# A change to a kernel

A Trainium2 kernel in Tile for eight cores. Each change is traced through the code before it is run; then its result is given, and at the end why.

## The inputs

From the reference program:

~~~python
D_MODEL = 1024
BATCH = 1
SEQ = 1024
DEPTH = 1
GLA_HEADS = 4
GLA_V = D_MODEL // 2
GLA_DV = GLA_V // GLA_HEADS
GLA_DK = GLA_DV // 2
GLA_QK = GLA_HEADS * GLA_DK
GLA_GATE_RANK = 16
GLA_GATE_NORMALIZER = 16.0
HGRN_HEADS = 4
HGRN_V = D_MODEL - GLA_V
HGRN_DV = HGRN_V // HGRN_HEADS
HGRN_DK = 128
HGRN_K = HGRN_HEADS * HGRN_DK
MIX_WIDTH = GLA_V + HGRN_V
CHUNK = 64
D_FF = 4 * D_MODEL
N_MOD = 6
EPS = 1e-6
IN_SPLITS = (GLA_QK, GLA_QK, GLA_V, GLA_GATE_RANK, GLA_V,
             HGRN_K, HGRN_K, HGRN_V, HGRN_V)
IN_WIDTH = sum(IN_SPLITS)
IN_OFFSETS = [int(o) for o in np.cumsum(IN_SPLITS)[:-1]]
kernel_name = "hymba_style_gla_hgrn2_adaln_layer"
_drawn_inputs = setup_float32
def setup_float32(seed: int = 0) -> dict:
    key = jax.random.key(0)
    ks = jax.random.split(key, 14)
    nrm = jax.random.normal
    f32 = jnp.float32
    return {
        "x": nrm(ks[0], (BATCH, SEQ, D_MODEL), f32),
        "c": nrm(ks[1], (BATCH, D_MODEL), f32),
        "w_ada": nrm(ks[2], (DEPTH, D_MODEL, N_MOD * D_MODEL), f32) * (D_MODEL ** -0.5),
        "b_ada": nrm(ks[3], (DEPTH, N_MOD * D_MODEL), f32) * 0.02,
        "w_in": nrm(ks[4], (DEPTH, D_MODEL, IN_WIDTH), f32) * (D_MODEL ** -0.5),
        "gla_gate_w2": nrm(ks[5], (DEPTH, GLA_GATE_RANK, GLA_QK), f32) * (GLA_GATE_RANK ** -0.5),
        "gla_gate_b2": nrm(ks[6], (DEPTH, GLA_QK), f32) * 0.02,
        "gla_norm_g": 1.0 + 0.02 * nrm(ks[7], (DEPTH, GLA_DV), f32),
        "hgrn_lb_logits": nrm(ks[8], (DEPTH + 1, HGRN_K), f32) * 0.1,
        "hgrn_norm_g": 1.0 + 0.02 * nrm(ks[9], (DEPTH, HGRN_DV), f32),
        "w_out": nrm(ks[10], (DEPTH, MIX_WIDTH, D_MODEL), f32) * (MIX_WIDTH ** -0.5),
        "w_mlp1": nrm(ks[11], (DEPTH, D_MODEL, D_FF), f32) * (D_MODEL ** -0.5),
        "w_mlp2": nrm(ks[12], (DEPTH, D_FF, D_MODEL), f32) * (D_FF ** -0.5),
        "final_norm_g": 1.0 + 0.02 * nrm(ks[13], (D_MODEL,), f32),
    }
def setup_float32(seed=0):
    import zlib
    import numpy as np
    out = dict(_drawn_inputs(seed))
    spreads = {}
    factors = {'gla_gate_b2': 8.0,
     'gla_norm_g': 8.0,
     'hgrn_lb_logits': 8.0,
     'hgrn_norm_g': 8.0,
     'final_norm_g': 2.838}
    for name, (base, spread) in spreads.items():
        noise = np.random.default_rng([zlib.crc32(name.encode()), seed]).standard_normal(out[name].shape)
        drawn = base * np.exp(spread * noise) if base else spread * noise
        out[name] = __import__('jax').numpy.asarray(drawn.astype(out[name].dtype))
    for name, factor in factors.items():
        out[name] = (out[name] * factor).astype(out[name].dtype)
    return out
def setup_inputs():
    return {k: jnp.asarray(v).astype(jnp.bfloat16) for k, v in setup_float32(0).items()}
~~~

## The kernel

This version passes the check below. Lines that stand in the diff are not repeated here, as marked.

~~~python
import ml_dtypes
import numpy as np
import concourse.bass as bass
import concourse.tile as tile
from concourse import mybir
from concourse.expressions import smax, smin
from contextlib import ExitStack
F32 = mybir.dt.float32
BF16 = mybir.dt.bfloat16
ACT = mybir.ActivationFunctionType
ALU = mybir.AluOpType
AX = mybir.AxisListType
ENG = mybir.EngineType
ALL = ("core_a", "core_b", "hbm")
GROUPS = [list(range(8))]
EPS = 1e-6
def input_shard_spec():
    return {
        "c": (None, ALL),
        "w_ada": (None, ALL, None),
    }
def _core_table():
    tab = np.zeros((8, 128, 8), np.float32)
    for r in range(8):
        h = float(r >= 4)
        g = 1.0 - h
        tab[r, :, 0] = h
        tab[r, :, 1] = g
        tab[r, :, 2] = -1.0 if g else 1.0
        tab[r, :, 3] = -g
        tab[r, :, 4] = 0.5 if h else 0.0
        if g:
            tab[r, :64, 4] = 0.125
        tab[r, :, 5] = 0.5 * h
        tab[r, :, 6] = 1.0 if h else 1.0 / 16.0
        tab[r, :, 7] = -tab[r, :, 6]
    return tab
def kernel(tc, ins, outs):
    nc = tc.nc
    out = outs[0]
    x, c, w_ada, b_ada = ins["x"], ins["c"], ins["w_ada"], ins["b_ada"]
    w_in, w2g, b2g = ins["w_in"], ins["gla_gate_w2"], ins["gla_gate_b2"]
    w_out, w_m1, w_m2 = ins["w_out"], ins["w_mlp1"], ins["w_mlp2"]
    core_tab = nc.inline_tensor(_core_table(), name="core_tab")
    mask_np = np.zeros((128, 64), np.float32)
    for s in range(128):
        mask_np[s, s % 64:] = 1.0
    cst_np = np.concatenate([np.eye(128, dtype=np.float32), mask_np], axis=1).astype(ml_dtypes.bfloat16)
    cst_d = nc.inline_tensor(cst_np, name="cst")
    pid = nc.partition_id(engines=[ENG.SP, ENG.Pool])
    mx = smax(pid - 4, 0)
    g = smin(smax(pid - 3, 0), 1)
    hd = pid - g * 4
    def at(v, hi):
        return nc.s_assert_within(v, 0, hi)
    with ExitStack() as st:
        per = st.enter_context(tc.tile_pool(name="per", bufs=1))
        psA = st.enter_context(tc.tile_pool(name="psA", bufs=1, space=bass.MemoryType.PSUM))
        early = per
        def bank(nm, tag, dt=F32):
            return psA.tile([128, 512 if dt == F32 else 1024], dt, name=nm, tag=tag)
        def ptile(sh, dt, nm, **kw):
            return per.tile(list(sh), dt, name=nm, **kw)
# ... lines 64 to 139 stand in the diff
            load(wo[:, i * 2:i * 2 + 2, :], w_out[0, i * 256:(i + 1) * 256, :].rearrange("(k p) f -> p k f", p=128))
        w1 = []
        for i in range(16):
# ... lines 143 to 245 stand in the diff
        def proj_v(h, tag):
# ... lines 247 to 296 stand in the diff
            nc.vector.tensor_copy(mids[:, 1 + h * 8:9 + h * 8].unsqueeze(2), mid)
            RHO[h] = sb("rho", h, F32, (128, 8))
            lo = 1 - h
            nc.vector.tensor_tensor(RHO[h][:, lo:8], mids[:, 1 + h * 8 + lo:9 + h * 8], mids[:, h * 8 + lo:8 + h * 8], ALU.subtract)
# ... lines 301 to 317 stand in the diff
        def q_fin(h):
            nc.vector.tensor_tensor(QR[h][:], QR[h][:], EP[h][:], ALU.mult)
        def v_evac(h):
            V[h] = sb("v", h, BF16, (128, 4, 128))
            nc.scalar.copy(V[h][:], vp[h][:].rearrange("p (r c) -> p r c", c=128))
# ... lines 323 to 350 stand in the diff
                up[h].append(uv)
# ... lines 352 to 369 stand in the diff
                nc.tensor.matmul(op[h][:, i * 128:i * 128 + 128], V[h][:, i, :], scz[h][:, i, :], start=(i == 0), stop=False)
        def inter(h):
            for n in range(8):
                if TT[h][n] is not None:
                    nc.tensor.matmul(op[h][:, n * 64:n * 64 + 64], TT[h][n][:], QR[h][:, n * 64:n * 64 + 64], start=False, stop=(n == 7))
        SQ = [None, None]
        def norm_a(h):
# ... lines 377 to 389 stand in the diff
                mT[h][:], U[h][:].rearrange("p (s f) -> p s f", s=8), remote_sem=cc.sems[2 + h], rearrange="R p S f -> S p R f")
            cc.wait_inc(cc.sems[2 + h], inc, acquire=[mT[h][:]])
        mod1 = ptile([128, 32], F32, "mod1")
# ... lines 393 to 504 stand in the diff
                w = w1[q * 4 + j // 2]
                for k in range(8):
                    nc.tensor.matmul(pv[:, j, :], w[:, k, (j % 2) * 128:(j % 2 + 1) * 128], h2T[h][:, k, :], start=(k == 0), stop=(k == 7))
            ur = ptile([128, 8, 64], BF16, f"ur{h}{q}", tag="ur", bufs=2)
            nc.scalar.activation(ur[:], pv, ACT.Relu)
            nc.vector.tensor_tensor(uT[:, q * 8:q * 8 + 8, rs], ur[:], ur[:], ALU.mult)
        out_half(0)
        mlp1(0, 0)
        out_half(1)
        every = ptile([128, 8, 1024], BF16, "every", tag="wo")
        cc2 = cx.enter_context(tc.collective(replica_groups=GROUPS, shared_outs=[every[:]], sems=1))
        for q in range(1, 4):
            mlp1(0, q)
            mlp1(1, q - 1)
        mlp1(1, 3)
        w2 = []
        for i in range(16):
            t = ptile([128, 2, 1024], BF16, f"w2_{i}", tag=f"ring{i}")
            load(t[:], w_m2[0, i * 256:(i + 1) * 256, :].rearrange("(k p) f -> p k f", p=128))
            w2.append(t)
        yv = [bank(f"y2{b}", f"p{b}")[:, 0:256].rearrange("p (m c) -> p m c", m=2) for b in range(4)]
        def mlp2(j, m):
            nc.tensor.matmul(yv[m // 2][:, m % 2, :], w2[j // 2][:, j % 2, m * 128:(m + 1) * 128], uT[:, j, :],
                             start=(j == 0 and m % 2 == 0), stop=(j == 31 and m % 2 == 1))
        for j in range(28):
# ... lines 530 to 537 stand in the diff
        def fin_pe(b):
            for m in (2 * b, 2 * b + 1):
                nc.tensor.matmul(ssf[:, 0:1], sq2[:, m, :], ones[:, 0:1], start=(m == 0), stop=(m == 7))
                nc.tensor.transpose(pfv[:, m, :], xg[:, m, :], ident)
        for b in range(4):
            for m in (2 * b, 2 * b + 1):
                for j in range(28, 32):
                    mlp2(j, m)
            for m in (2 * b, 2 * b + 1):
                nc.vector.scalar_tensor_tensor(x2T[:, m, :], yv[b][:, m % 2, :], mod1[:, 24 + m:25 + m], x1T[:, m, :], ALU.mult, ALU.add)
                nc.vector.tensor_scalar(xg[:, m, :], x2T[:, m, :], bad[:, 48 + m:49 + m], None, op0=ALU.mult)
            nc.scalar.activation(sq2[:, 2 * b:2 * b + 2, :], x2T[:, 2 * b:2 * b + 2, :], ACT.Square)
            if b >= 2:
                fin_pe(b - 2)
        fin_pe(2)
        fin_pe(3)
# ... lines 554 to 560 stand in the diff
        cc2.wait_inc(cc2.sems[0], inc, acquire=[every[:]])
        cx.close()
        for h in range(2):
            nc.sync.dma_start(
                out=out[0, h * 512:(h + 1) * 512, :].rearrange("(r j) f -> j r f", j=64), in_=every[h * 64:(h + 1) * 64, :, :])
        ms.close()
~~~

## The check

Each version is built for the chip and then run in the instruction-level simulator with its race detector on. The run must end, and the outputs must be finite and agree with the reference within bounds. A version can fail by a data race, a semaphore race, a deadlock, NaN or inf, wrong values, a read of memory that it has not written, or a refusal by the build. The simulator fills memory that was never written with NaN and refuses most reads of bytes that still belong to an earlier tile. Tile gives a tile its slot at its first write; tiles of one tag take their slots in the order in which the code first writes them, while other ready work may be reordered; a deadlock over slots is found when the kernel is built. The race detector takes semaphore waits and drains, with what follows from them, as order. Queue order serves between TensorE's matmuls and transposes, except in the row-tile case below; on another engine it does not order a compute instruction's write after an earlier compute instruction's read, whatever the distance. It also counts as data races, when nothing orders them, two engines on one PSUM bank and 32-partition quadrant, reads included; two matmuls from different row tiles of one tiling mode into one bank and quadrant; and two Pool instructions in which different Q7 cores both read or both write the same 16 partitions, the cores being counted from each operand's start partition. A wait on an engine's compute instruction covers its earlier compute instructions. Most reads of SBUF or PSUM bytes last written under another tensor's name are refused, padding included.

## Change 1, to the kernel above

~~~diff
--- before.py
+++ after.py
@@ -64,76 +64,171 @@
         mg0 = ptile([128, 8, 16], F32, "mg0")
         mg1 = ptile([128, 8, 32], F32, "mg1")
         mT = [ptile([128, 8, 64], BF16, f"mT{h}") for h in range(2)]
+        xT = [ptile([128, 8, 8, 64], BF16, f"xT{h}", tag=f"xT{h}") for h in range(2)]
         ms = ExitStack()
         ms.enter_context(tc.manual_schedule(engines={ENG.PE, ENG.Activation, ENG.DVE, ENG.SP}))
         cx = ExitStack()
         cc = cx.enter_context(tc.collective(
-            replica_groups=GROUPS, shared_outs=[mg0[:], mg1[:], mT[0][:], mT[1][:]], sems=4))
+            replica_groups=GROUPS, shared_outs=[mg0[:], mg1[:], mT[0][:], mT[1][:], xT[0][:], xT[1][:]], sems=6))
         big = []
+        def after(i, j, why):
+            tc.add_manual_dep(
+                i.ins, j.ins.name,
+                mybir.DependencyInfo(mybir.DependencyClass.Sync, mybir.DependencyReason.DATA), reason=why)
         def load(dst, src, depth=3):
             i = nc.sync.dma_start(out=dst, in_=src)
             big.append(i)
             if len(big) > depth:
-                tc.add_manual_dep(
-                    i.ins, big[-1 - depth].ins.name,
-                    mybir.DependencyInfo(mybir.DependencyClass.Sync, mybir.DependencyReason.DATA),
-                    reason="limit the loads in flight")
+                after(i, big[-1 - depth], "limit the loads in flight")
             return i
         def wcols(off, n):
             return w_in[0, :, bass.ds(at(off, 3600 - n), n)].rearrange("(k p) f -> p k f", p=128)
+        xo = ptile([128, 1024], BF16, "xo")
+        nc.sync.dma_start(out=xo[0:64, :], in_=x[0, bass.ds(at(pid * 64, 448), 64), :])
+        nc.sync.dma_start(out=xo[64:128, :], in_=x[0, bass.ds(at(pid * 64 + 512, 960), 64), :])
         c_t = ptile([128, 1], BF16, "c_t")
-        nc.sync.dma_start(out=c_t[:], in_=c[0, :].rearrange("(p o) -> p o", o=1))
+        nc.scalar.dma_start(out=c_t[:], in_=c[0, :].rearrange("(p o) -> p o", o=1))
         wa0 = ptile([128, 2048], BF16, "wa0", tag="wa0")
-        nc.sync.dma_start(out=wa0[:], in_=w_ada[0, :, 0:2048])
+        nc.scalar.dma_start(out=wa0[:], in_=w_ada[0, :, 0:2048])
         cst = ptile([128, 192], BF16, "cst")
         nc.scalar.dma_start(out=cst[:], in_=cst_d[:, :])
         ident, mask = cst[:, 0:128], cst[:, 128:192]
         bada_t = ptile([56, 128], BF16, "bada_t")
         nc.scalar.dma_start(out=bada_t[0:48, :], in_=b_ada[0, :].rearrange("(j p) -> j p", p=128))
         nc.scalar.dma_start(out=bada_t[48:56, :], in_=ins["final_norm_g"][:].rearrange("(j p) -> j p", p=128))
+        wlr = ptile([128, 8, 16], BF16, "wlr")
+        nc.sync.dma_start(out=wlr[:], in_=w_in[0, :, 1024:1040].rearrange("(k p) f -> p k f", p=128))
         tab = ptile([128, 8], F32, "tab")
         nc.gpsimd.dma_start(out=tab[:], in_=core_tab[bass.ds(pid, 1), :, :].rearrange("o p f -> (o p) f"))
-        wlr = ptile([128, 8, 16], BF16, "wlr")
-        nc.gpsimd.dma_start(out=wlr[:], in_=w_in[0, :, 1024:1040].rearrange("(k p) f -> p k f", p=128))
         w2t = ptile([16, 128], BF16, "w2t")
         b2t = ptile([1, 128], BF16, "b2t")
         nc.gpsimd.memset(w2t[:], 0.0)
         nc.gpsimd.memset(b2t[:], 0.0)
         nc.gpsimd.dma_start(out=w2t[:, 0:64], in_=w2g[0, :, bass.ds(at(hd * 64, 192), 64)])
         nc.gpsimd.dma_start(out=b2t[:, 0:64], in_=b2g[:, bass.ds(at(hd * 64, 192), 64)])
-        lbl = ptile([128, 2], BF16, "lbl")
-        ng = ptile([128, 2], BF16, "ng")
-        for i in range(2):
-            nc.gpsimd.dma_start(
-                out=lbl[:, i:i + 1],
-                in_=ins["hgrn_lb_logits"][i, bass.ds(at(hd * 128, 384), 128)].rearrange("(p o) -> p o", o=1))
-        nc.gpsimd.dma_start(out=ng[:, 0:1], in_=ins["gla_norm_g"][0, :].rearrange("(p o) -> p o", o=1))
-        nc.gpsimd.dma_start(out=ng[:, 1:2], in_=ins["hgrn_norm_g"][0, :].rearrange("(p o) -> p o", o=1))
         wz = ptile([128, 8, 128], BF16, "wz")
         wq = ptile([128, 8, 128], BF16, "wq")
         wv = ptile([128, 8, 128], BF16, "wv")
         wg = ptile([128, 8, 128], BF16, "wg")
-        xt = []
-        def load_x(r):
-            t = ptile([128, 1024], BF16, f"xt{r}", tag=f"x{r}")
-            nc.sync.dma_start(out=t[:], in_=x[0, r * 128:(r + 1) * 128, :])
-            xt.append(t)
-        for r in range(4):
-            load_x(r)
-        load(wz[:], wcols(pid * 128 + 1552, 128), depth=8)
-        for r in range(4, 8):
-            load_x(r)
-        load(wq[:, :, 0:64], wcols(pid * 64 + mx * 64 + g * 1296, 64), depth=8)
-        load(wq[:, :, 64:128], wcols(pid * 64 + mx * 64 + g * 1104 + 256, 64), depth=8)
-        load(wv[:], wcols(pid * 128 + g * 1552 + 512, 128))
+        nc.sync.dma_start(out=wz[:], in_=wcols(pid * 128 + 1552, 128))
+        nc.sync.dma_start(out=wq[:, :, 0:64], in_=wcols(pid * 64 + mx * 64 + g * 1296, 64))
+        nc.sync.dma_start(out=wq[:, :, 64:128], in_=wcols(pid * 64 + mx * 64 + g * 1104 + 256, 64))
+        lbl = ptile([128, 2], BF16, "lbl")
+        ng = ptile([128, 2], BF16, "ng")
+        for i in range(2):
+            nc.sync.dma_start(
+                out=lbl[:, i:i + 1],
+                in_=ins["hgrn_lb_logits"][i, bass.ds(at(hd * 128, 384), 128)].rearrange("(p o) -> p o", o=1))
+        nc.sync.dma_start(out=ng[:, 0:1], in_=ins["gla_norm_g"][0, :].rearrange("(p o) -> p o", o=1))
+        nc.sync.dma_start(out=ng[:, 1:2], in_=ins["hgrn_norm_g"][0, :].rearrange("(p o) -> p o", o=1))
+        flagH, flagG = tab[:, 0:1], tab[:, 1:2]
+        ones = ptile([128, 128], BF16, "ones")
+        nc.vector.memset(ones[:], 1.0)
+        ones1 = ptile([1, 512], BF16, "ones1")
+        nc.vector.memset(ones1[:], 1.0)
+        epsc = ptile([128, 1], F32, "epsc")
+        nc.vector.memset(epsc[:], EPS)
+        scz = []
+        for h in range(2):
+            z = ptile([128, 4, 128], BF16, f"scz{h}")
+            nc.vector.memset(z[:], 0.0)
+            scz.append(z)
+        warm = ptile([128, 512], BF16, "warm")
+        nc.vector.memset(warm[:], 1.0)
+        nc.scalar.preload_act_table_set("natural_log_exp_and_others")
+        xs = ptile([128, 2], F32, "xs")
+        sj = ptile([128, 1024], BF16, "sj")
+        ct = ptile([128, 1], F32, "ct")
+        nc.scalar.activation(ct[:], c_t[:], ACT.Exp, scale=-1.0)
+        nc.scalar.activation(sj[:, 0:512], xo[:, 0:512], ACT.Square, accum_out=xs[:, 0:1])
+        nc.vector.tensor_scalar(ct[:], ct[:], 1.0, None, op0=ALU.add)
+        nc.vector.reciprocal(ct[:], ct[:])
+        cs = ptile([128, 1], BF16, "cs")
+        nc.vector.tensor_tensor(cs[:], c_t[:], ct[:], ALU.mult)
+        nc.vector.scalar_tensor_tensor(sj[:, 512:], xo[:, 512:], 1.0, xo[:, 512:], ALU.mult, ALU.mult, accum_out=xs[:, 1:2])
+        xr = ptile([128, 1], F32, "xr")
+        nc.vector.tensor_tensor(xr[:], xs[:, 0:1], xs[:, 1:2], ALU.add)
+        nc.scalar.activation(xr[:], xr[:], ACT.Ln, scale=1.0 / 1024, bias=epsc[:])
+        nc.scalar.activation(xr[:], xr[:], ACT.Exp, scale=-0.5)
+        xn = ptile([128, 1024], BF16, "xn")
+        nc.vector.tensor_scalar(xn[:], xo[:], xr[:], None, op0=ALU.mult)
+        pst = bank("pst", "p0", BF16)
+        ptv = pst[:].rearrange("p (k c) -> p k c", k=8)
+        for k in range(8):
+            nc.tensor.transpose(ptv[:, k, :], xn[:, k * 128:(k + 1) * 128], ident)
+        xnT = [ptile([128, 8, 64], BF16, f"xnT{h}") for h in range(2)]
+        nc.vector.tensor_copy(xnT[0][:], ptv[:, :, 0:64])
+        nc.scalar.copy(xnT[1][:], ptv[:, :, 64:128])
+        psm = bank("psm", "p4")
+        for j in range(16):
+            nc.tensor.matmul(psm[:, j:j + 1], wa0[:, j * 128:(j + 1) * 128], cs[:], start=True, stop=True)
+        mp0 = ptile([128, 16], F32, "mp0")
+        nc.vector.tensor_copy(mp0[:], psm[:, 0:16])
+        inc = cc.remote_dma_broadcast_einops(mg0[:], mp0[:], remote_sem=cc.sems[0], repeat="R p f -> S p R f")
+        cc.wait_inc(cc.sems[0], inc, acquire=[mg0[:]])
+        for h in range(2):
+            inc = cc.remote_dma_broadcast_einops(
+                xT[h][:].rearrange("p r k c -> p r (k c)"), xnT[h][:].rearrange("p k c -> p (k c)"),
+                remote_sem=cc.sems[4 + h], repeat="R p f -> S p R f")
+            cc.wait_inc(cc.sems[4 + h], inc, acquire=[xT[h][:]])
+        psb = bank("psb", "p5", BF16)
+        nc.tensor.transpose(psb[:, 0:56], bada_t[:], ident[0:56, 0:56])
+        bad = ptile([128, 56], F32, "bad")
+        nc.vector.tensor_copy(bad[:], psb[:, 0:56])
+        xoT = ptile([128, 8, 128], BF16, "xoT")
+        pso = bank("pso", "p1", BF16)
+        pov = pso[:].rearrange("p (k c) -> p k c", k=8)
+        for k in range(8):
+            nc.tensor.transpose(pov[:, k, :], xo[:, k * 128:(k + 1) * 128], ident)
+        nc.scalar.copy(xoT[:], pov)
+        pslr = bank("pslr", "p5", BF16)
+        plv = pslr[:].rearrange("p (k c) -> p k c", k=8)
+        for k in range(8):
+            nc.tensor.transpose(plv[0:16, k, :], wlr[:, k, :], ident)
+        lrT = ptile([16, 8, 128], BF16, "lrT")
+        nc.vector.tensor_copy(lrT[:], plv[0:16])
+        nc.vector.tensor_scalar(w2t[:], w2t[:], tab[0:16, 1:2], None, op0=ALU.mult)
+        nc.vector.tensor_scalar(b2t[:], b2t[:], tab[0:1, 1:2], None, op0=ALU.mult)
+        wze = ptile([128, 8, 128], BF16, "wze")
+        for hh in range(2):
+            psz = bank(f"psz{hh}", f"p{6 + hh}")
+            pzv = psz[:].rearrange("p (k c) -> p k c", k=4)
+            for k in range(4):
+                nc.tensor.matmul(pzv[:, k, :], lrT[:, hh * 4 + k, :], w2t[:], start=True, stop=True)
+            nc.vector.scalar_tensor_tensor(wze[:, hh * 4:hh * 4 + 4, :], wz[:, hh * 4:hh * 4 + 4, :], flagH, pzv, ALU.mult, ALU.add)
+        wm = bank("wm", "p2")
+        for i in range(9):
+            nc.tensor.matmul(wm[:], ones[:], warm[:], start=True, stop=True)
+        k4 = ptile([128, 8], F32, "k4")
+        lb, ck, ab, nck, gain = (k4[:, i:i + 1] for i in range(5))
+        lf32 = ptile([128, 2], F32, "lf32")
+        nc.vector.tensor_copy(lf32[:], lbl[:])
+        lm = ptile([128, 1], F32, "lm")
+        nc.vector.tensor_tensor(lm[:], lf32[:, 0:1], lf32[:, 1:2], ALU.max)
+        nc.vector.tensor_scalar(lf32[:], lf32[:], lm[:], None, op0=ALU.subtract)
+        nc.scalar.activation(lf32[:], lf32[:], ACT.Exp)
+        gf = ptile([128, 2], F32, "gf")
+        nc.vector.tensor_copy(gf[:], ng[:])
+        nc.vector.tensor_tensor(gf[:, 0:1], gf[:, 0:1], flagG, ALU.mult)
+        nc.vector.scalar_tensor_tensor(gain, gf[:, 1:2], flagH, gf[:, 0:1], ALU.mult, ALU.add)
+        nc.vector.tensor_scalar(gain, gain, 0.5, None, op0=ALU.mult)
+        ls = ptile([128, 1], F32, "ls")
+        nc.vector.tensor_tensor(ls[:], lf32[:, 0:1], lf32[:, 1:2], ALU.add)
+        nc.vector.reciprocal(ls[:], ls[:])
+        nc.vector.scalar_tensor_tensor(lb, lf32[:, 0:1], ls[:], flagH, ALU.mult, ALU.mult)
+        nc.vector.scalar_tensor_tensor(ck, lf32[:, 1:2], ls[:], flagH, ALU.mult, ALU.mult)
+        nc.vector.tensor_tensor(ab, lb, flagG, ALU.add)
+        nc.vector.tensor_scalar(nck, ck, -1.0, None, op0=ALU.mult)
+        mod0 = ptile([128, 16], F32, "mod0")
+        nc.vector.tensor_reduce(mod0[:], mg0[:].rearrange("p r j -> p j r"), axis=AX.X, op=ALU.add)
+        nc.vector.tensor_tensor(mod0[:], mod0[:], bad[:, 0:16], ALU.add)
+        m_i = nc.vector.tensor_scalar(mod0[:, 8:16], mod0[:, 8:16], 1.0, None, op0=ALU.add)
+        after(load(wv[:], wcols(pid * 128 + g * 1552 + 512, 128)), m_i, "behind the gather")
         load(wg[:], wcols(pid * 128 + g * 1536 + 1040, 128))
-        xo = ptile([128, 1024], BF16, "xo")
-        load(xo[0:64, :], x[0, bass.ds(at(pid * 64, 448), 64), :])
-        load(xo[64:128, :], x[0, bass.ds(at(pid * 64 + 512, 960), 64), :])
         wa1 = []
-        for i in range(4):
-            t = ptile([128, 1024], BF16, f"wa1_{i}", tag=f"x{i}")
-            load(t[:], w_ada[0, :, 2048 + i * 1024:3072 + i * 1024])
+        for i in range(2):
+            t = ptile([128, 2048], BF16, f"wa1_{i}")
+            load(t[:], w_ada[0, :, 2048 + i * 2048:4096 + i * 2048])
             wa1.append(t)
         wo = ptile([128, 8, 1024], BF16, "wo", tag="wo")
         for i in range(4):
@@ -143,103 +238,15 @@
             t = ptile([128, 8, 256], BF16, f"w1_{i}", tag=f"ring{i}")
             load(t[:], w_m1[0, :, i * 256:(i + 1) * 256].rearrange("(k p) f -> p k f", p=128))
             w1.append(t)
-        flagH, flagG = tab[:, 0:1], tab[:, 1:2]
-        ones = ptile([128, 128], BF16, "ones")
-        nc.gpsimd.memset(ones[:], 1.0)
-        ones1 = ptile([1, 512], BF16, "ones1")
-        nc.gpsimd.memset(ones1[:], 1.0)
-        epsc = ptile([128, 1], F32, "epsc")
-        nc.gpsimd.memset(epsc[:], EPS)
-        scz = []
-        for h in range(2):
-            z = ptile([128, 4, 128], BF16, f"scz{h}")
-            nc.gpsimd.memset(z[:], 0.0)
-            scz.append(z)
-        nc.scalar.preload_act_table_set("natural_log_exp_and_others")
-        ct = ptile([128, 1], F32, "ct")
-        nc.scalar.activation(ct[:], c_t[:], ACT.Exp, scale=-1.0)
-        nc.vector.tensor_scalar(ct[:], ct[:], 1.0, None, op0=ALU.add)
-        nc.vector.reciprocal(ct[:], ct[:])
-        cs = ptile([128, 1], BF16, "cs")
-        nc.vector.tensor_tensor(cs[:], c_t[:], ct[:], ALU.mult)
-        psm = bank("psm", "p4")
-        for j in range(16):
-            nc.tensor.matmul(psm[:, j:j + 1], wa0[:, j * 128:(j + 1) * 128], cs[:], start=True, stop=True)
-        mp0 = ptile([128, 16], F32, "mp0")
-        nc.vector.tensor_copy(mp0[:], psm[:, 0:16])
-        inc = cc.remote_dma_broadcast_einops(mg0[:], mp0[:], remote_sem=cc.sems[0], repeat="R p f -> S p R f")
-        cc.wait_inc(cc.sems[0], inc, acquire=[mg0[:]])
-        psb = bank("psb", "p5", BF16)
-        nc.tensor.transpose(psb[:, 0:56], bada_t[:], ident[0:56, 0:56])
-        bad = ptile([128, 56], F32, "bad")
-        nc.vector.tensor_copy(bad[:], psb[:, 0:56])
-        xs = ptile([128, 8], F32, "xs")
-        xr = ptile([128, 8], F32, "xr")
-        xT = ptile([128, 8, 1024], BF16, "xT", tag="xT")
-        XN = [None] * 8
-        def x_stat(r):
-            if r % 2 == 0:
-                sj = ptile([128, 1024], BF16, f"sja{r}", tag="sja")
-                nc.scalar.activation(sj[:], xt[r][:], ACT.Square, accum_out=xs[:, r:r + 1])
-            else:
-                sj = ptile([128, 1024], BF16, f"sjv{r}", tag="sjv")
-                nc.vector.scalar_tensor_tensor(sj[:], xt[r][:], 1.0, xt[r][:], ALU.mult, ALU.mult, accum_out=xs[:, r:r + 1])
-        def x_norm(r):
-            p = slice(r, r + 2)
-            nc.scalar.activation(xr[:, p], xs[:, p], ACT.Ln, scale=1.0 / 1024, bias=epsc[:])
-            nc.scalar.activation(xr[:, p], xr[:, p], ACT.Exp, scale=-0.5)
-            for i in (r, r + 1):
-                XN[i] = ptile([128, 1024], BF16, f"xn{i}", tag="xn", bufs=4)
-                nc.vector.tensor_scalar(XN[i][:], xt[i][:], xr[:, i:i + 1], None, op0=ALU.mult)
-        def x_tr(h):
-            pts = [bank(f"pt{h}{b}", f"p{b}", BF16) for b in range(4)]
-            pv = [p[:].rearrange("p (k r c) -> p k r c", k=2, r=4) for p in pts]
-            for i in range(4):
-                for k in range(8):
-                    nc.tensor.transpose(pv[k // 2][:, k % 2, i, :], XN[h * 4 + i][:, k * 128:(k + 1) * 128], ident)
-            return pv
-        def x_evac(h, pv):
+        xm = [ptile([128, 8, 512], BF16, f"xm{h}") for h in range(2)]
+        def x_mod(h):
             for k in range(8):
-                d = xT[:, k, h * 512:(h + 1) * 512]
-                s = pv[k // 2][:, k % 2].rearrange("p r c -> p (r c)")
-                if k % 3 == 2:
-                    nc.scalar.activation(d, s, ACT.Identity, scale=mod0[:, 8 + k:9 + k], bias=mod0[:, k:k + 1])
-                else:
-                    nc.vector.tensor_scalar(d, s, mod0[:, 8 + k:9 + k], mod0[:, k:k + 1], op0=ALU.mult, op1=ALU.add)
-        mod0 = ptile([128, 16], F32, "mod0")
-        x_stat(0)
-        x_stat(1)
-        x_norm(0)
-        x_stat(2)
-        x_stat(3)
-        x_norm(2)
-        pv0 = x_tr(0)
-        x_stat(4)
-        x_stat(5)
-        nc.vector.tensor_reduce(mod0[:], mg0[:].rearrange("p r j -> p j r"), axis=AX.X, op=ALU.add)
-        nc.vector.tensor_tensor(mod0[:], mod0[:], bad[:, 0:16], ALU.add)
-        nc.vector.tensor_scalar(mod0[:, 8:16], mod0[:, 8:16], 1.0, None, op0=ALU.add)
-        x_evac(0, pv0)
-        pslr = bank("pslr", "p5", BF16)
-        plv = pslr[:].rearrange("p (k c) -> p k c", k=8)
-        for k in range(8):
-            nc.tensor.transpose(plv[0:16, k, :], wlr[:, k, :], ident)
-        lrT = ptile([16, 8, 128], BF16, "lrT")
-        nc.scalar.copy(lrT[:], plv[0:16])
-        nc.gpsimd.tensor_scalar(w2t[:], w2t[:], tab[0:16, 1:2], None, op0=ALU.mult)
-        nc.gpsimd.tensor_scalar(b2t[:], b2t[:], tab[0:1, 1:2], None, op0=ALU.mult)
-        wze = ptile([128, 8, 128], BF16, "wze")
-        for hh in range(2):
-            psz = bank(f"psz{hh}", f"p{6 + hh}")
-            pzv = psz[:].rearrange("p (k c) -> p k c", k=4)
-            for k in range(4):
-                nc.tensor.matmul(pzv[:, k, :], lrT[:, hh * 4 + k, :], w2t[:], start=True, stop=True)
-            nc.vector.scalar_tensor_tensor(wze[:, hh * 4:hh * 4 + 4, :], wz[:, hh * 4:hh * 4 + 4, :], flagH, pzv, ALU.mult, ALU.add)
+                nc.vector.tensor_scalar(xm[h][:, k, :].rearrange("p (r c) -> p r c", r=8), xT[h][:, :, k, :], mod0[:, 8 + k:9 + k], mod0[:, k:k + 1], op0=ALU.mult, op1=ALU.add)
         zp, qp, gp, vp = [None] * 2, [None] * 2, [None] * 2, [None] * 2
         def proj(w, h, nm, tag, bias=None):
             ps = bank(f"ps_{nm}{h}", tag)
             for k in range(8):
-                nc.tensor.matmul(ps[:], w[:, k, :], xT[:, k, h * 512:(h + 1) * 512], start=(k == 0), stop=(k == 7 and bias is None))
+                nc.tensor.matmul(ps[:], w[:, k, :], xm[h][:, k, :], start=(k == 0), stop=(k == 7 and bias is None))
             if bias is not None:
                 nc.tensor.matmul(ps[:], bias[:], ones1[:], start=False, stop=True)
             return ps
@@ -247,50 +254,30 @@
             ps = bank(f"vp{h}", tag)
             for r in range(4):
                 for k in range(8):
-                    lo = h * 512 + r * 128
-                    nc.tensor.matmul(ps[:, r * 128:(r + 1) * 128], xT[:, k, lo:lo + 128], wv[:, k, :], start=(k == 0), stop=(k == 7))
+                    nc.tensor.matmul(ps[:, r * 128:(r + 1) * 128], xm[h][:, k, r * 128:(r + 1) * 128], wv[:, k, :], start=(k == 0), stop=(k == 7))
             return ps
-        k4 = ptile([128, 8], F32, "k4")
-        a0, a1h, ab, ck, nck, gain = (k4[:, i:i + 1] for i in range(6))
-        def consts():
-            lf32 = ptile([128, 2], F32, "lf32")
-            nc.vector.tensor_copy(lf32[:], lbl[:])
-            lm = ptile([128, 1], F32, "lm")
-            nc.vector.tensor_tensor(lm[:], lf32[:, 0:1], lf32[:, 1:2], ALU.max)
-            nc.vector.tensor_scalar(lf32[:], lf32[:], lm[:], None, op0=ALU.subtract)
-            nc.scalar.activation(lf32[:], lf32[:], ACT.Exp)
-            ls = ptile([128, 1], F32, "ls")
-            nc.vector.tensor_tensor(ls[:], lf32[:, 0:1], lf32[:, 1:2], ALU.add)
-            nc.vector.reciprocal(ls[:], ls[:])
-            nc.vector.scalar_tensor_tensor(a0, lf32[:, 0:1], ls[:], flagH, ALU.mult, ALU.mult)
-            nc.vector.scalar_tensor_tensor(ck, lf32[:, 1:2], ls[:], flagH, ALU.mult, ALU.mult)
-            nc.vector.tensor_scalar(ck, ck, 0.5, None, op0=ALU.mult)
-            nc.vector.scalar_tensor_tensor(a1h, flagG, 0.5, ck, ALU.mult, ALU.add)
-            nc.vector.tensor_tensor(ab, a0, a1h, ALU.add)
-            nc.vector.tensor_scalar(nck, ck, -1.0, None, op0=ALU.mult)
-            gf = ptile([128, 2], F32, "gf")
-            nc.vector.tensor_copy(gf[:], ng[:])
-            nc.vector.tensor_tensor(gf[:, 0:1], gf[:, 0:1], flagG, ALU.mult)
-            nc.vector.scalar_tensor_tensor(gain, gf[:, 1:2], flagH, gf[:, 0:1], ALU.mult, ALU.add)
-            nc.vector.tensor_scalar(gain, gain, 0.5, None, op0=ALU.mult)
-        consts()
         def sb(nm, h, dt=BF16, sh=(128, 512)):
             return ptile(sh, dt, f"{nm}{h}")
-        T_, RL, LF, CUM, EP, EM, RHO, QR, KR, KT, V, U = ([None, None] for _ in range(12))
+        SG, W, LF, CUM, EP, EM, RHO, QR, KR, KT, V, U = ([None, None] for _ in range(12))
         mids = ptile([128, 17], F32, "mids")
-        def z_tanh(h):
-            T_[h] = sb("t", h, F32)
-            nc.scalar.activation(T_[h][:], zp[h][:], ACT.Tanh, scale=0.5)
-            RL[h] = sb("rl", h, F32)
-            nc.scalar.activation(RL[h][:], zp[h][:], ACT.Relu, scale=tab[:, 3:4])
-            nc.vector.scalar_tensor_tensor(T_[h][:], T_[h][:], tab[:, 2:3], T_[h][:], ALU.mult, ALU.max)
-        def z_ln(h):
+        def z_a(h):
+            SG[h] = sb("sg", h, F32)
+            W[h] = sb("w", h, F32)
+            nc.scalar.activation(SG[h][:], zp[h][:], ACT.Abs)
+            nc.scalar.activation(SG[h][:], SG[h][:], ACT.Exp, scale=-1.0)
+            nc.scalar.activation(SG[h][:], SG[h][:], ACT.Ln, bias=1.0)
+        def z_w(h):
+            nc.vector.scalar_tensor_tensor(W[h][:], zp[h][:], 0.0, SG[h][:], ALU.min, ALU.subtract)
+        def z_b(h):
             LF[h] = sb("lf", h, F32)
-            nc.scalar.activation(LF[h][:], T_[h][:], ACT.Ln, scale=a1h, bias=ab)
+            nc.scalar.activation(SG[h][:], W[h][:], ACT.Exp)
+            nc.scalar.activation(LF[h][:], SG[h][:], ACT.Ln, scale=ck, bias=ab)
+        def z_wg(h):
+            nc.gpsimd.tensor_scalar(W[h][:], W[h][:], flagG, None, op0=ALU.mult)
         def z_scan(h):
             CUM[h] = sb("cum", h, F32)
             init = 0.0 if h == 0 else CUM[0][:, 511:512]
-            nc.vector.tensor_tensor_scan(CUM[h][:], LF[h][:], RL[h][:], init, ALU.add, ALU.subtract)
+            nc.vector.tensor_tensor_scan(CUM[h][:], LF[h][:], W[h][:], init, ALU.add, ALU.add)
             cv = CUM[h][:].rearrange("p (n c) -> p n c", c=64)
             mid = cv[:, :, 31:32]
             nc.vector.tensor_tensor(LF[h][:].rearrange("p (n c) -> p n c", c=64), cv, mid.to_broadcast([128, 8, 64]), ALU.subtract)
@@ -301,17 +288,19 @@
         def z_exp(h):
             EP[h], EM[h] = sb("ep", h), sb("em", h)
             nc.scalar.activation(EM[h][:], LF[h][:], ACT.Exp, scale=tab[:, 7:8])
-            nc.scalar.activation(EP[h][:], LF[h][:], ACT.Exp, scale=tab[:, 6:7])
             lo = 1 - h
             nc.scalar.activation(RHO[h][:, lo:8], RHO[h][:, lo:8], ACT.Exp, scale=tab[:, 6:7])
-        def k_pre(h):
+            nc.scalar.activation(EP[h][:], LF[h][:], ACT.Exp, scale=tab[:, 6:7])
+        def k_ts(h):
             KR[h] = sb("kr", h)
-            nc.vector.tensor_scalar(KR[h][:], T_[h][:], nck, ck, op0=ALU.mult, op1=ALU.add)
+            nc.gpsimd.tensor_scalar(KR[h][:], SG[h][:], nck, ck, op0=ALU.mult, op1=ALU.add)
+        def k_a(h):
             nc.vector.scalar_tensor_tensor(KR[h][0:64, :], qp[h][64:128, :], tab[0:64, 1:2], KR[h][0:64, :], ALU.mult, ALU.add)
-        def q_pre(h):
+        def q_act(h):
             QR[h] = sb("qr", h)
             nc.scalar.activation(QR[h][:], qp[h][:], ACT.Tanh, scale=0.5)
-            nc.vector.tensor_scalar(QR[h][:], QR[h][:], tab[:, 5:6], tab[:, 4:5], op0=ALU.mult, op1=ALU.add)
+            nc.gpsimd.tensor_scalar(QR[h][:], QR[h][:], tab[:, 5:6], tab[:, 4:5], op0=ALU.mult, op1=ALU.add)
+        def q_pre(h):
             nc.vector.tensor_tensor(QR[h][:], qp[h][:], QR[h][:], ALU.mult)
         def k_fin(h):
             nc.vector.tensor_tensor(KR[h][:], KR[h][:], EM[h][:], ALU.mult)
@@ -323,28 +312,33 @@
         def g_act(h):
             U[h] = sb("u", h)
             nc.scalar.activation(U[h][:], gp[h][:], ACT.Tanh, scale=0.5)
+        def g_mul(h):
             nc.vector.scalar_tensor_tensor(U[h][:], U[h][:], 1.0, gp[h][:], ALU.add, ALU.mult)
+        ktv = [None, None]
         def kt_pe(h):
-            ktp = bank(f"ktp{h}", "p5", BF16)
-            kv = ktp[:, 0:512].rearrange("p (r c) -> p r c", c=128)
+            ktp = bank(f"ktp{h}", "p2", BF16)
+            ktv[h] = ktp[:, 0:512].rearrange("p (r c) -> p r c", c=128)
             for r in range(4):
-                nc.tensor.transpose(kv[:, r, :], KR[h][:, r * 128:(r + 1) * 128], ident)
+                nc.tensor.transpose(ktv[h][:, r, :], KR[h][:, r * 128:(r + 1) * 128], ident)
+        def kt_ev(h):
             KT[h] = sb("kt", h, BF16, (128, 4, 128))
-            nc.vector.tensor_copy(KT[h][:], kv)
+            nc.vector.tensor_copy(KT[h][:], ktv[h])
+        scv = [None, None]
         def sc_pe(h):
-            scp = bank(f"scp{h}", "p4")
-            scv = scp[:, 0:256].rearrange("p (r c) -> p r c", c=64)
+            scp = bank(f"scp{h}", f"p{6 + h}")
+            scv[h] = scp[:, 0:256].rearrange("p (r c) -> p r c", c=64)
             for n in range(8):
                 lo = (n % 2) * 64
-                nc.tensor.matmul(scv[lo:lo + 64, n // 2, :], KR[h][:, n * 64:n * 64 + 64], QR[h][:, n * 64:n * 64 + 64], start=True, stop=True)
+                nc.tensor.matmul(scv[h][lo:lo + 64, n // 2, :], KR[h][:, n * 64:n * 64 + 64], QR[h][:, n * 64:n * 64 + 64], start=True, stop=True)
+        def sc_ev(h):
             for lo in (0, 64):
-                nc.vector.tensor_tensor(scz[h][lo:lo + 64, :, lo:lo + 64], scv[lo:lo + 64], mask[lo:lo + 64].unsqueeze(1).to_broadcast([64, 4, 64]), ALU.mult)
+                nc.vector.tensor_tensor(scz[h][lo:lo + 64, :, lo:lo + 64], scv[h][lo:lo + 64], mask[lo:lo + 64].unsqueeze(1).to_broadcast([64, 4, 64]), ALU.mult)
         up = [None, None]
         def u_pe(h):
             up[h] = []
             for par in range(2):
                 lo = par * 64
-                ub = bank(f"up{h}{par}", f"p{6 + par}")
+                ub = bank(f"up{h}{par}", f"p{4 + par}")
                 uv = ub[:].rearrange("p (r c) -> p r c", c=128)
                 for i in range(4):
                     nc.tensor.matmul(uv[:, i, :], KT[h][lo:lo + 64, i, :], V[h][lo:lo + 64, i, :], start=True, stop=True)
@@ -352,18 +346,25 @@
         op = [None, None]
         Q = [None]
         TT = [[None] * 8, [None] * 8]
-        def chain(h):
+        def chain(h, fill=()):
+            fill = list(fill)
             for n in range(8):
                 u = up[h][n % 2][:, n // 2, :]
-                Qn = ptile([128, 128], F32, f"Q{h}{n}", tag="Q", bufs=4)
+                Qn = ptile([128, 128], F32, f"Q{h}{n}", tag="Q", bufs=6)
                 if h == 0 and n == 0:
                     nc.vector.tensor_copy(Qn[:], u)
                 else:
                     T = ptile([128, 128], BF16, f"T{h}{n}", tag="T", bufs=8)
-                    nc.gpsimd.tensor_scalar(T[:], Q[0], RHO[h][:, n:n + 1], None, op0=ALU.mult)
+                    nc.vector.scalar_tensor_tensor(Qn[:], Q[0], RHO[h][:, n:n + 1], u, ALU.mult, ALU.add)
+                    if fill:
+                        fill.pop(0)()
+                        nc.gpsimd.tensor_scalar(T[:], Q[0], RHO[h][:, n:n + 1], None, op0=ALU.mult)
+                    else:
+                        nc.vector.tensor_scalar(T[:], Q[0], RHO[h][:, n:n + 1], None, op0=ALU.mult)
                     TT[h][n] = T
-                    nc.vector.scalar_tensor_tensor(Qn[:], Q[0], RHO[h][:, n:n + 1], u, ALU.mult, ALU.add)
                 Q[0] = Qn[:]
+            for f in fill:
+                f()
         def intra(h):
             op[h] = bank(f"op{h}", f"p{h}")
             for i in range(4):
@@ -377,13 +378,13 @@
             SQ[h] = sb("sq", h)
             nc.scalar.activation(SQ[h][:], op[h][:], ACT.Square)
             nc.vector.scalar_tensor_tensor(U[h][:], op[h][:], gain, U[h][:], ALU.mult, ALU.mult)
+        ssp = [None, None]
         def norm_pe(h):
-            ssp = bank(f"ssp{h}", f"p{4 + h}")
-            nc.tensor.matmul(ssp[:], ones[:], SQ[h][:], start=True, stop=True)
-            return ssp
-        def norm_b(h, ssp):
-            rn = RL[h]
-            nc.scalar.activation(rn[:], ssp[:], ACT.Ln, scale=1.0 / 128, bias=epsc[:])
+            ssp[h] = bank(f"ssp{h}", f"p{6 + h}")
+            nc.tensor.matmul(ssp[h][:], ones[:], SQ[h][:], start=True, stop=True)
+        def norm_b(h):
+            rn = W[h]
+            nc.scalar.activation(rn[:], ssp[h][:], ACT.Ln, scale=1.0 / 128, bias=epsc[:])
             nc.scalar.activation(SQ[h][:], rn[:], ACT.Exp, scale=-0.5)
             nc.vector.tensor_tensor(U[h][:], U[h][:], SQ[h][:], ALU.mult)
             inc = cc.remote_dma_broadcast_einops(
@@ -393,112 +394,108 @@
         def mod_part():
             psm1 = bank("psm1", "p3")
             for j in range(32):
-                nc.tensor.matmul(psm1[:, j:j + 1], wa1[j // 8][:, (j % 8) * 128:(j % 8 + 1) * 128], cs[:], start=True, stop=True)
+                nc.tensor.matmul(psm1[:, j:j + 1], wa1[j // 16][:, (j % 16) * 128:(j % 16 + 1) * 128], cs[:], start=True, stop=True)
             mp1 = ptile([128, 32], F32, "mp1")
-            nc.vector.tensor_copy(mp1[:], psm1[:, 0:32])
+            nc.scalar.copy(mp1[:], psm1[:, 0:32])
             inc = cc.remote_dma_broadcast_einops(mg1[:], mp1[:], remote_sem=cc.sems[1], repeat="R p f -> S p R f")
             cc.wait_inc(cc.sems[1], inc, acquire=[mg1[:]])
         def mod_fin():
             nc.vector.tensor_reduce(mod1[:], mg1[:].rearrange("p r j -> p j r"), axis=AX.X, op=ALU.add)
             nc.vector.tensor_tensor(mod1[:], mod1[:], bad[:, 16:48], ALU.add)
             nc.vector.tensor_scalar(mod1[:, 16:24], mod1[:, 16:24], 1.0, None, op0=ALU.add)
-        xoT = ptile([128, 8, 128], BF16, "xoT")
-        def xo_pe():
-            pso = bank("pso", "p2", BF16)
-            pov = pso[:].rearrange("p (k c) -> p k c", k=8)
-            for k in range(8):
-                nc.tensor.transpose(pov[:, k, :], xo[:, k * 128:(k + 1) * 128], ident)
-            nc.vector.tensor_copy(xoT[:], pov)
-        x_norm(4)
-        x_stat(6)
-        x_stat(7)
-        x_norm(6)
+        x_mod(0)
+        zp[0] = proj(wze, 0, "z", "p4", b2t)
+        qp[0] = proj(wq, 0, "q", "p6")
+        z_a(0)
+        z_w(0)
+        z_b(0)
+        z_wg(0)
+        k_ts(0)
+        x_mod(1)
+        zp[1] = proj(wze, 1, "z", "p5", b2t)
+        qp[1] = proj(wq, 1, "q", "p7")
+        z_scan(0)
+        k_a(0)
+        z_a(1)
+        z_exp(0)
+        z_w(1)
+        k_fin(0)
+        z_b(1)
+        z_wg(1)
+        k_ts(1)
+        vp[0] = proj_v(0, "p0")
+        v_evac(0)
         nc.scalar.preload_act_table_set("exp_and_others")
-        zp[0] = proj(wze, 0, "z", "p4", b2t)
-        z_tanh(0)
-        pv1 = x_tr(1)
-        x_evac(1, pv1)
-        qp[0] = proj(wq, 0, "q", "p6")
-        zp[1] = proj(wze, 1, "z", "p5", b2t)
-        z_tanh(1)
-        qp[1] = proj(wq, 1, "q", "p7")
-        nc.scalar.preload_act_table_set("natural_log_exp_and_others")
-        z_ln(0)
-        z_scan(0)
-        z_ln(1)
-        k_pre(0)
+        q_act(0)
+        q_act(1)
+        kt_pe(0)
+        kt_ev(0)
+        vp[1] = proj_v(1, "p1")
+        u_pe(0)
         z_scan(1)
-        vp[0] = proj_v(0, "p0")
-        nc.scalar.preload_act_table_set("exp_and_others")
-        z_exp(0)
-        k_fin(0)
+        k_a(1)
+        z_exp(1)
+        v_evac(1)
+        k_fin(1)
         q_pre(0)
         q_fin(0)
-        v_evac(0)
-        k_pre(1)
-        kt_pe(0)
+        mod_part()
         sc_pe(0)
-        z_exp(1)
-        k_fin(1)
-        q_pre(1)
-        q_fin(1)
-        u_pe(0)
-        vp[1] = proj_v(1, "p1")
-        chain(0)
-        v_evac(1)
         kt_pe(1)
+        chain(0, [lambda: kt_ev(1), lambda: sc_ev(0), lambda: q_pre(1), lambda: q_fin(1)])
+        gp[0] = proj(wg, 0, "g", "p3")
+        g_act(0)
+        u_pe(1)
+        intra(0)
         sc_pe(1)
-        intra(0)
-        xo_pe()
-        gp[0] = proj(wg, 0, "g", "p2")
-        g_act(0)
         inter(0)
-        u_pe(1)
-        chain(1)
-        mod_part()
-        gp[1] = proj(wg, 1, "g", "p3")
+        gp[1] = proj(wg, 1, "g", "p2")
         g_act(1)
         nc.scalar.preload_act_table_set("natural_log_exp_and_others")
-        norm_a(0)
+        g_mul(0)
+        chain(1, [lambda: sc_ev(1), lambda: norm_a(0), lambda: g_mul(1)])
         intra(1)
-        s0 = norm_pe(0)
-        norm_b(0, s0)
+        norm_pe(0)
+        norm_b(0)
+        mod_fin()
         inter(1)
-        mod_fin()
         norm_a(1)
-        s1 = norm_pe(1)
-        norm_b(1, s1)
+        norm_pe(1)
+        norm_b(1)
         cx.close()
         x1T = ptile([128, 8, 128], F32, "x1T")
         h2T = [None, None]
         def out_half(h):
             rs = slice(h * 64, h * 64 + 64)
-            yp = bank(f"yp{h}", f"p{2 + h}")
-            yv = yp[:].rearrange("p (m c) -> p m c", m=8)
-            for m in range(8):
-                for k in range(8):
-                    nc.tensor.matmul(yv[:, m, :], wo[:, k, m * 128:(m + 1) * 128], mT[h][:, k, :], start=(k == 0), stop=(k == 7))
-                nc.vector.scalar_tensor_tensor(x1T[:, m, rs], yv[:, m, :], mod1[:, m:m + 1], xoT[:, m, rs], ALU.mult, ALU.add)
             s2 = ptile([128, 8, 64], BF16, f"s2{h}")
-            for q in range(2):
-                nc.scalar.activation(s2[:, q * 4:q * 4 + 4, :], x1T[:, q * 4:q * 4 + 4, rs], ACT.Square)
-            ssq = bank(f"ssq{h}", f"p{4 + h}")
+            for b in range(2):
+                yp = bank(f"yp{h}{b}", (("p3", "p4"), ("p5", "p2"))[h][b])
+                yv = yp[:, 0:256].rearrange("p (m c) -> p m c", m=4)
+                for m in range(4):
+                    for k in range(8):
+                        lo = (b * 4 + m) * 128
+                        nc.tensor.matmul(yv[:, m, :], wo[:, k, lo:lo + 128], mT[h][:, k, :], start=(k == 0), stop=(k == 7))
+                for i in range(4):
+                    m = b * 4 + i
+                    nc.vector.scalar_tensor_tensor(x1T[:, m, rs], yv[:, i, :], mod1[:, m:m + 1], xoT[:, m, rs], ALU.mult, ALU.add)
+                nc.scalar.activation(s2[:, b * 4:b * 4 + 4, :], x1T[:, b * 4:b * 4 + 4, rs], ACT.Square)
+            ssq = bank(f"ssq{h}", f"p{6 + h}")
             for m in range(8):
                 nc.tensor.matmul(ssq[:, 0:64], ones[:], s2[:, m, :], start=(m == 0), stop=(m == 7))
             r2 = ptile([128, 64], F32, f"r2{h}")
             nc.scalar.activation(r2[:], ssq[:, 0:64], ACT.Ln, scale=1.0 / 1024, bias=epsc[:])
             nc.scalar.activation(r2[:], r2[:], ACT.Exp, scale=-0.5)
-            hn = ptile([128, 8, 64], F32, f"hn{h}", tag=("x7", "sja")[h])
+            hn = ptile([128, 8, 64], F32, f"hn{h}")
             nc.vector.tensor_tensor(hn[:], x1T[:, :, rs], r2[:].unsqueeze(1).to_broadcast([128, 8, 64]), ALU.mult)
             ht = ptile([128, 8, 64], BF16, f"h2T{h}")
             for m in range(8):
                 nc.vector.tensor_scalar(ht[:, m, :], hn[:, m, :], mod1[:, 16 + m:17 + m], mod1[:, 8 + m:9 + m], op0=ALU.mult, op1=ALU.add)
             h2T[h] = ht
-        uT = ptile([128, 32, 128], BF16, "uT", tag="xT")
+        uT = ptile([128, 32, 128], BF16, "uT", tag="xT0")
         nb = [0]
         def mlp1(h, q):
             rs = slice(h * 64, h * 64 + 64)
-            pu = bank(f"pu{h}{q}", f"p{(6, 7, 4, 5)[nb[0] % 4]}")
+            pu = bank(f"pu{h}{q}", f"p{(0, 1, 6, 7)[nb[0] % 4]}")
             nb[0] += 1
             pv = pu[:].rearrange("p (j c) -> p j c", j=8)
             for j in range(8):
@@ -530,8 +527,8 @@
             for m in range(8):
                 mlp2(j, m)
         x2T = ptile([128, 8, 128], F32, "x2T", tag="wa0")
-        sq2 = ptile([128, 8, 128], BF16, "sq2", tag="x6")
-        xg = ptile([128, 8, 128], BF16, "xg", tag="x4")
+        sq2 = ptile([128, 8, 128], BF16, "sq2", tag="xm6")
+        xg = ptile([128, 8, 128], BF16, "xg", tag="xm4")
         ssf = bank("ssf", "p4")
         pf = bank("pf", "p5", BF16)
         pfv = pf[:].rearrange("p (m c) -> p m c", m=8)
@@ -554,7 +551,7 @@
         rf = ptile([128, 1], F32, "rf")
         nc.scalar.activation(rf[:], ssf[:, 0:1], ACT.Ln, scale=1.0 / 1024, bias=epsc[:])
         nc.scalar.activation(rf[:], rf[:], ACT.Exp, scale=-0.5)
-        fin = ptile([128, 1024], BF16, "fin", tag="x5")
+        fin = ptile([128, 1024], BF16, "fin", tag="xm5")
         nc.vector.tensor_scalar(fin[:, 0:640], pf[:, 0:640], rf[:], None, op0=ALU.mult)
         nc.scalar.activation(fin[:, 640:1024], pf[:, 640:1024], ACT.Copy, scale=rf[:])
         inc = cc2.remote_dma_broadcast_einops(every[:], fin[:], remote_sem=cc2.sems[0], repeat="R p f -> S p R f")
~~~

### Trace

1. The diff, hunk by hunk.
 - Setup: adds `xT0`/`xT1` as shared outputs, `sems=6` and helper `after`. The eight `xt` loads become one own-rows tile `xo`. `wa0` and `c_t` move to the Scalar queue, `wlr`, `lbl` and `ng` to SP.
 - Preparation: new tiles `warm`, `sj`, `xn`, `xnT0/1`, with `xoT` made early. Banks used are p0, p4, p5, p1, p5, p6, p7, p2. Two broadcasts use sems 4 and 5. `wa1` becomes two tiles of 2048 columns with their own tags.
 - Modulation: `xm0/1` replace `xT`, and `proj` and `proj_v` read them.
 - Gates: `SG` and `W` replace `T_` and `RL`. Some work moves to Pool.
 - Recurrence: `ktp` goes to p2, `scp` to p6/p7, `up` to p4/p5, `Q` gets bufs 6, and `chain` takes fillers.
 - Tail: `ssp` goes to p6/p7, `yp` is split over p3, p4, p5, p2, and `mlp1` cycles 0, 1, 6, 7. `hn` gets its own tags, `uT` takes tag `xT0`, and `sq2`, `xg`, `fin` take `xm6`, `xm4`, `xm5`.

2. Token layout. Rank r loads x rows r*64.. into `xo[0:64]` and 512+r*64.. into `xo[64:128]`. The bounds are 448 and 960, and both hold at r=7. `ptv[:, :, 0:64]` gives half 0 and `64:128` gives half 1. `xT[h]` receives slot r as (k c). `x_mod` reads `xT[h][:, :, k, :]` into `(r c)` of `xm`, so column r*64+c is token h*512+r*64+c. First, middle and last r agree. Each semaphore index (0 to 5) belongs to one broadcast and one wait. The shared buffers are distinct.

3. Gate algebra. `SG` = ln(1+exp(-|z|)) and `W` = min(z,0)-SG, which is log sigmoid. `SG` is then rewritten as exp(W), the sigmoid. For HGRN, `ab`=lb, so LF = ln(ck*sig+lb), and `W` times `flagG` is 0. For GLA, ck=0 and ab=1, so LF=0 and W stays. The scan adds both. `KR` is ck-ck*sig for HGRN and 0 for GLA before `k_a`. The values agree.

4. Does the Pool rewrite of `W` break `z_b`? Its activation reads `W` first, and `z_wg` follows in code. Tile tracks that write-after-read, so the order is kept. All operands of Pool's `tensor_scalar` calls here (`W`, `SG`, `KR`, `QR`, `Q[0]`, `T`, and the scalars from `tab`, `k4` and `RHO`) are SBUF tiles. None is PSUM, which Pool could not reach.

5. Do the PSUM banks form a cycle under the fixed order?
 - p4: `psm` is copied to `mp0`, then comes zp0, whose readers `z_a`, `z_w` come before up00. `chain(0)` reads up00 before `u_pe(1)` writes its successor. `chain(1)` precedes `yp01`.
 - p5: `psb`, `pslr`, zp1, up01, up11, `yp10`, each with its readers ahead of the next writer.
 - p6: psz0, qp0 (last reader `q_pre(0)`), scp0 (read by `sc_ev(0)` inside `chain(0)`), ssp0, ssq0.
 - p7: psz1, qp1, last read by `q_pre(1)` as the third filler, then `sc_pe(1)`.
 - p2: `wm`, ktp0, ktp1 (`kt_ev(1)` is the first filler), gp1, yp11.
 - p3: psm1, gp0, yp00.
 No writer is coded ahead of a reader it needs.

6. Do the `T` slots wedge? `chain(0)` makes 7 and `chain(1)` makes 8, over 8 slots. T10 takes slot 8. T11 needs T01 released, and its reader `inter(0)`, on PE, stands before `chain(1)` in code. `inter(0)` needs only `QR[0]`, `TT[0]` and op0, all earlier. `Q` is consumed in step with six slots. This closes.

7. Fillers in `chain(1)`: n=0 runs `sc_ev(1)`, since h=1 takes the else branch at once. n=1 runs `norm_a(0)`, whose `U[0]` was finished by `g_mul(0)`. n=2 runs `g_mul(1)`, after `g_act(1)`. `intra(1)` then reads `scz[1]`. Nothing is read before its write.

8. Does the space still fit? Every SBUF tile is in `per` with bufs=1 unless stated, one slot per tag, sized to its largest. Removed: eight x tags 16384, `xn` 4x2048=8192, `sja`+`sjv` 4096, together 28672. Added: `warm` 1024, `sj` 2048, `xn` 2048, `xnT` 2048, `xm` 16384, `wa1` 8192, `hn` 4096, two `Q` slots 1024, and `sq2`/`xg`/`fin` 6144, together 43008. Net growth is 14336 bytes. `xT` is 16384 before and after. A full sum is due.

9. Bytes per partition, small tiles rounded up to 32:
 - `mg0` 512, `mg1` 1024, `mT` 2048, `xT` 16384, `xo` 2048, `c_t` 32, `wa0` 4096: 26144.
 - `cst` 384, `bada_t` 256, `wlr` 256, `tab` 32, `w2t`+`b2t` 512, four weights 8192, `lbl`+`ng` 64: 35840.
 - `ones` 256, `ones1` 1024, `epsc` 32, `scz` 2048, `warm` 1024, `xs` 32, `sj` 2048, `ct`/`cs`/`xr` 96: 42400.
 - `xn` 2048, `xnT` 2048, `mp0` 64, `bad` 224, `xoT` 2048, `lrT` 2048, `wze` 2048, constants 160, `mod0` 64: 53152.
 - `wa1` 8192, `wo` 16384, sixteen rings 65536, `xm` 16384: 159648.
 - `SG`,`W`,`LF`,`CUM` 16384, eight bf16 pairs 16384, `mids`+`RHO` 160: 192576.
 - `Q` 3072, `T` 2048, `mod1`+`mp1` 256, `x1T` 4096, `s2` 2048, `r2` 512, `hn` 4096, `h2T` 2048, `ur` 2048: 212800.
 - `xm6`, `xm4`, `xm5` 6144, `rf` 32: 218976.

10. The limit. The Trainium skill's SBUF page gives 224 KiB active less 16 KiB descriptor scratch, about 208 KiB or 212992 bytes. 218976 is 5984 over. The earlier version comes to about 204640 and fits. Could the last three tiles share? `tag="xm6"`, `"xm4"` and `"xm5"` name no other tile. The modulated tiles are `f"xm{h}"`, tags `xm0` and `xm1`. Formerly `x6`, `x4`, `x5` were slots of the input rows. So these 6144 bytes are fresh, and without them the sum would be 212832, just inside. `uT` on `xT0` and `x2T` on `wa0` do share and are already counted once.

11. Weighing. Layout, gate values, bank order and fillers hold. The one fault found is the SBUF total, about 5.8 KiB above the usable space. It would be met at the build, before any instruction runs, on every schedule. Remaining doubt lies in how exactly the allocator's limit and slot packing work. The forecast is a refusal for lack of space.

Verdict before the run: the build refuses it (chance of passing: 27 in 100).

### Result

The version was refused by the build.

~~~text
ValueError: Not enough space for pool "per" with 213.84375 kb per partition, max_allocated=0 in MemoryType.SB. There was 207.8740234375 kb per partition left
Pool allocated at kernel.py:68
~~~

## Trying a fix

Steps 9 and 10 found it: 213.84375 kb is their 218976 bytes, and the 207.8740234375 kb left is 212863. `xm6`, `xm4`, `xm5` name fresh slots. A repair must free 6113 bytes; the dead `xm0`/`xm1` slots serve, also for `hn`, whose shared tags were likewise lost.

~~~diff
--- before.py
+++ after.py
@@ -239,5 +239,5 @@
             load(t[:], w_m1[0, :, i * 256:(i + 1) * 256].rearrange("(k p) f -> p k f", p=128))
             w1.append(t)
-        xm = [ptile([128, 8, 512], BF16, f"xm{h}") for h in range(2)]
+        xm = [ptile([128, 8, 512], BF16, f"xm{h}", tag=f"xm{h}") for h in range(2)]
         def x_mod(h):
             for k in range(8):
@@ -486,5 +486,5 @@
             nc.scalar.activation(r2[:], ssq[:, 0:64], ACT.Ln, scale=1.0 / 1024, bias=epsc[:])
             nc.scalar.activation(r2[:], r2[:], ACT.Exp, scale=-0.5)
-            hn = ptile([128, 8, 64], F32, f"hn{h}")
+            hn = ptile([128, 8, 64], F32, f"hn{h}", tag=f"xm{h}")
             nc.vector.tensor_tensor(hn[:], x1T[:, :, rs], r2[:].unsqueeze(1).to_broadcast([128, 8, 64]), ALU.mult)
             ht = ptile([128, 8, 64], BF16, f"h2T{h}")
@@ -528,6 +528,6 @@
                 mlp2(j, m)
         x2T = ptile([128, 8, 128], F32, "x2T", tag="wa0")
-        sq2 = ptile([128, 8, 128], BF16, "sq2", tag="xm6")
-        xg = ptile([128, 8, 128], BF16, "xg", tag="xm4")
+        sq2 = ptile([128, 8, 128], BF16, "sq2", tag="xm0")
+        xg = ptile([128, 8, 128], BF16, "xg", tag="xm1")
         ssf = bank("ssf", "p4")
         pf = bank("pf", "p5", BF16)
@@ -552,5 +552,5 @@
         nc.scalar.activation(rf[:], ssf[:, 0:1], ACT.Ln, scale=1.0 / 1024, bias=epsc[:])
         nc.scalar.activation(rf[:], rf[:], ACT.Exp, scale=-0.5)
-        fin = ptile([128, 1024], BF16, "fin", tag="xm5")
+        fin = ptile([128, 1024], BF16, "fin", tag="xm0")
         nc.vector.tensor_scalar(fin[:, 0:640], pf[:, 0:640], rf[:], None, op0=ALU.mult)
         nc.scalar.activation(fin[:, 640:1024], pf[:, 640:1024], ACT.Copy, scale=rf[:])
~~~

The total falls by 6144 for the three tail tiles and by 4096 for the two `hn` tiles, to 208736 bytes, 4127 below the space left. New risk is slot order: `xm0` serves `hn0`, `sq2`, `fin`, and `xm1` serves `hn1`, `xg`. Every earlier reader precedes the next first write, and `fin` needs `rf`, which already follows the reads of `sq2`. A race or deadlock that the refusal hid remains possible. Chance of passing: 77 in 100.

The patched version passed the check.

The run confirms that with the late tiles on `xm0` and `xm1` the build finds room and the check passes, though the patched version was not run on a chip. It does not test the `hn` hunk alone. The patch cures the fault for the check. It gives up the separate slots of `hn0`, `hn1`, `sq2`, `xg` and `fin`, and keeps the rest of the change. The slot of `xT1`, last read by `x_mod(1)`, was another place to share.

## Why change 1 failed

Without `offset=`, only tiles of one tag share slots, by Tile's pool rules. With `bufs=1` a tag holds one slot for as long as its pool is open, here the whole kernel, as large as its largest tile, unless its tiles pass their own `bufs`. Before the change `sq2`, `xg` and `fin` borrowed `"x6"`, `"x4"` and `"x5"`, slots of the input rows, and `hn` borrowed `("x7", "sja")[h]`. Removing those owners took the sharing away. That costs 10240 bytes (6144 for the three tail tiles and 4096 for `hn`) of the 14336 by which the pool grows; the other 4096 would have fitted.

On a chip. The build refuses this version, so no program exists and nothing reaches a chip.

The trace in hindsight. The forecast was right. Step 10, on step 9's sum, decided it, and the unmatched tags it names are the cause. Step 10 is false in its limit: "about 208 KiB or 212992 bytes. 218976 is 5984 over". The builder had 212863 left, so the excess is 6113 bytes, and step 11's "about 5.8 KiB above" should be 5.97. Its conclusion that the total without the three tiles fits still holds by arithmetic, by 31 bytes rather than 160; no run tested it, because the patched version also shares the `hn` slots. The refusal settles step 11's doubt whether the version fits. The pass of the patched version bears out the bank, gate and filler conclusions of steps 2 to 7 for the check.

To carry over. When a change removes or renames the tiles whose tags later tiles borrow, look up each borrowed tag among the tiles that still exist, and add the whole pool in bytes where the total lies near the limit.
